# A change to a kernel

A Trainium2 kernel in raw Bass. Each change is traced through the code before it is run; then its result is given, and at the end why.

## The inputs

From the reference program:

~~~python
D_MODEL = 1024
BATCH = 1
SEQ = 512
DEPTH = 1
GRID_W = 64
CTX_LEN = 256
HEAD_DIM = 64
ATTN_Q_HEADS = 8
ATTN_KV_HEADS = 2
ATTN_GROUP = ATTN_Q_HEADS // ATTN_KV_HEADS
WINDOW = 128
ATTN_BLOCK = 128
ROPE_BASE = 10000.0
DN_HEADS = 8
DN_HEAD_DIM = 64
CONV_W = 3
CHUNK = 64
N_DIR = 2
D_FF = 4 * D_MODEL
EPS = 1e-6
NEG_INF = -1e30
ATTN_WIDTH = ATTN_Q_HEADS * HEAD_DIM
KV_WIDTH = ATTN_KV_HEADS * HEAD_DIM
DN_WIDTH = DN_HEADS * DN_HEAD_DIM
IN_SPLITS = (ATTN_WIDTH, KV_WIDTH, KV_WIDTH, DN_WIDTH, DN_WIDTH, DN_WIDTH, DN_WIDTH,
             N_DIR * DN_HEADS, N_DIR * DN_HEADS, D_MODEL, D_MODEL)
IN_WIDTH = 4 * DN_WIDTH + ATTN_WIDTH + 2 * KV_WIDTH + 2 * N_DIR * DN_HEADS + 2 * D_MODEL
DEPTH_2 = 2
POOL_WIDTH = 512
POOL_WINDOWS = (2, 4, 8, 16)
POOL_GROUPS = len(POOL_WINDOWS)
POOL_GC = POOL_WIDTH // POOL_GROUPS
N_HEADS = 4
V_DIM = 2 * HEAD_DIM
QK_WIDTH = N_HEADS * 2 * HEAD_DIM
ATTN_WIDTH_2 = N_HEADS * V_DIM
MIX_WIDTH = POOL_WIDTH + ATTN_WIDTH_2
def setup_inputs(seed=0):
    out = dict(first_inputs(seed))
    for name, value in second_inputs(seed + 1).items():
        if name != "x":
            out[name + "_2"] = value
    return out
def setup_inputs(seed=0):
    import zlib
    import numpy as np
    out = dict(_drawn_inputs(seed))
    spreads = {}
    factors = {'ctx': 3.89,
     'g_norm1': 2.672,
     'q_norm_g': 8.0,
     'k_norm_g': 8.0,
     'attn_sink': 8.0,
     'dn_norm_g': 5.29,
     'g_mix_2': 7.854,
     'g_mlp_2': 4.124,
     'lam_q2_2': 5.594,
     'g_subln_2': 22.165}
    for name, (base, spread) in spreads.items():
        noise = np.random.default_rng([zlib.crc32(name.encode()), seed]).standard_normal(out[name].shape)
        drawn = base * np.exp(spread * noise) if base else spread * noise
        out[name] = __import__('jax').numpy.asarray(drawn.astype(out[name].dtype))
    for name, factor in factors.items():
        out[name] = (out[name] * factor).astype(out[name].dtype)
    return out
~~~

## The kernel

This version passes the check below. Parts that the changes do not touch are left out, as marked.

~~~python
from contextlib import ExitStack
from itertools import cycle
import numpy as np
import concourse.bass as bass
from concourse import mybir
F32 = mybir.dt.float32
F32R = mybir.dt.float32r
BF16 = mybir.dt.bfloat16
ALU = mybir.AluOpType
ACT = mybir.ActivationFunctionType
AXX = mybir.AxisListType.X
P = 128
KT = 8
T = 512
TC = 256
# ... lines 16 to 37 left out
class Sig:
# ... lines 39 to 44 left out
    def also(self, name):
        self.at[name] = self.n
# ... lines 47 to 53 left out
class Banks:
# ... lines 55 to 59 left out
    def take(self, name, among=None, width=1):
        among = list(among or self.use)
        b = among[self.n % len(among)]
        self.n += 1
        old = {self.tenant[x] for x in range(b, b + width)} - {None}
        for x in range(b, b + width):
            self.tenant[x] = name
        self.at[name] = b
        return [s[o] for o in sorted(old, key=str) for s in self.by if o in s.at]
# ... lines 69 to 73 left out
def build(nc, I, out):
    ctx = ExitStack()
    with ctx:
# ... lines 77 to 81 left out
        acc = sig("tensor_done")
# ... lines 83 to 85 left out
        come = {n: sig(f"in_{n}") for n in ("par1", "ident", "x", "cx", "cst", "par2", "cs1", "cst2", "cx2", "rope", "wpl",
# ... lines 87 to 93 left out
        xT = sb("xT", [P, KT, T])
# ... lines 95 to 99 left out
        ones = sb("ones", [P, P])
        rs = sb("rs", [P, T])
        sq = sb("sq", [P, 2, T])
        mi = sb("mi", [P, 16])
        REST = 18432
        def region(names):
            st = ExitStack()
# ... lines 107 to 116 left out
        ps = Banks(psum, (act, dve))
# ... lines 118 to 128 left out
        def Q2(name, layer):
            a, w = po2[name]
            return par2[:, layer, a:a + w]
# ... lines 132 to 135 left out
        def of(tile, at=0, sl=slice(None)):
            return lambda k: pair(tile, at + k, sl)
# ... lines 138 to 232 left out
        final = {x[0]: n for n, x in enumerate(pieces)}
# ... lines 234 to 236 left out
        def sync_loads(e):
            for name, k, src, w, before in loads:
                if before in final:
                    e.wait_ge(*lo[final[before]])
# ... lines 241 to 277 left out
        def pe_tile(e, n, groups, kt=KT, middle=None):
            lhs = pe_piece(e, n)
            for i, (name, rhs, w, ready) in enumerate(groups):
                for t in ps.take(name):
                    e.wait_ge(*t)
                product(e, ps[name][:, 0:w], lhs, rhs, kt, name, ready, middle if i == len(groups) - 1 else None)
            acc.also(("used", n))
# ... lines 285 to 308 left out
        def act_silu_c(e, tag, c, u, waits):
# ... lines 310 to 314 left out
            e.activation(u, u, ACT.Exp, scale=-1.0).then_inc(*act())
# ... lines 316 to 345 left out
        def pe_ada_t(e, i):
            e.wait_ge(*act["ada", i])
            if i == 0:
                e.wait_ge(*come["ident"]["in"])
# ... lines 350 to 360 left out
        def dve_ada(e, i):
# ... lines 362 to 367 left out
            e.tensor_tensor(o, o, bias.rearrange("p (m o) -> p m o", o=1).to_broadcast([P, 4, 2]), ALU.add).then_inc(
                *dve(("mod", i)))
        def dve_gain(e, o, m, part_, j, g):
            e.scalar_tensor_tensor(o, m[:, part_ * 8:part_ * 8 + 8, j], 1.0, g, ALU.add, ALU.mult).then_inc(*dve())
        def act_square(e, tag, k, x, bufs):
            if k > 1:
                e.wait_ge(*dve[tag, "sum", k - 1])
            e.activation(bufs[min(k, 1)], x, ACT.Square).then_inc(*act((tag, "sq", k)))
        def dve_square_sum(e, tag, k, bufs):
            e.wait_ge(*act[tag, "sq", k])
            if k > 1:
                e.wait_ge(*dve[tag, "sum", k - 1])
            e.tensor_tensor(bufs[0], bufs[0], bufs[1], ALU.add).then_inc(*dve((tag, "sum", k)))
        def pe_stat(e, tag, n, bufs, among=None):
            for t in ps.take((tag, "st"), among):
                e.wait_ge(*t)
            e.wait_ge(*dve[tag, "sum", KT - 2])
            e.matmul(ps[tag, "st"][:, 0:n], ones[:, :], bufs[0], start=True, stop=False)
            e.wait_ge(*act[tag, "sq", KT - 1])
            e.matmul(ps[tag, "st"][:, 0:n], ones[:, :], bufs[1], start=False, stop=True).then_inc(*acc((tag, "st")))
        def act_root(e, name, o, src, scale):
            e.activation(o, src, ACT.Ln, scale=scale, bias=eps[0:o.shape[0], :]).then_inc(*act(name))
            e.wait_ge(*act.prev())
            e.activation(o, o, ACT.Exp, scale=-0.5).then_inc(*act((name, "root")))
        def act_rms(e, tag, n, o):
            e.wait_ge(*acc[tag, "st"])
            act_root(e, (tag, "st"), o, ps[tag, "st"][:, 0:n], 1.0 / 1024)
            act.also((tag, "rs"))
# ... lines 396 to 399 left out
        def act_norm(e, tag, bv, dst, bufs, ks=range(KT)):
            for k in ks:
                e.wait_ge(*dve[tag, "y", k])
                e.activation(dst[:, 0, k, :], bufs[k % 4], ACT.Identity, bias=bv(k)).then_inc(*act((tag, "hi", k)))
# ... lines 404 to 406 left out
        def dve_norm_steps(e, tag, x, r, av, bv, dst, bufs, stats=None):
            e.wait_ge(*act[stats or tag, "rs"])
            e.wait_ge(*dve.prev())
            for k in range(KT + 2):
# ... lines 411 to 416 left out
                if k >= 2:
                    e.wait_ge(*act[tag, "hi", k - 2])
                    e.scalar_tensor_tensor(dst[:, 1, k - 2, :], bufs[(k - 2) % 4], bv(k - 2),
                                           dst[:, 0, k - 2, :].bitcast(F32), ALU.add, ALU.subtract).then_inc(
                        *dve((tag, k - 2)))
        def act_head(e, name, dst, src, s, square, waits=()):
# ... lines 423 to 430 left out
            e.activation(s, src, ACT.Square).then_inc(*act(name))
# ... lines 432 to 439 left out
        def dve_head_scale(e, name, dst, g, r):
            e.wait_ge(*act[(name, "bd"), "root"])
            e.scalar_tensor_tensor(dst, dst, g, r, ALU.mult, ALU.mult).then_inc(*dve((name, "scaled")))
# ... lines 443 to 447 left out
        def dve_head_turn(e, name, n, dst, tables, r):
# ... lines 449 to 453 left out
            e.tensor_tensor(dst, dst, r, ALU.add).then_inc(*dve((name, "end")))
# ... lines 455 to 469 left out
        def pool_start(e):
            e.dma_start(par1[:, :], I["par1"]).then_inc(*come["par1"]("in", 16))
            e.dma_start(C("ident"), I["consts"][:, 0:128]).then_inc(*come["ident"]("in", 16))
            e.dma_start(xT[:, :, :], I["xT"]).then_inc(*come["x"]("in", 16))
            e.memset(ones[:, :], 1.0).then_inc(*pool("ones"))
# ... lines 475 to 477 left out
            e.dma_start(cx, I["ctxT"]).then_inc(*come["cx"]("in", 16))
            e.wait_ge(*raw_in[load_slot["ada", 3]]["ada", 3])
            e.dma_start(cst[:, 128:CW], I["consts"][:, 128:CW]).then_inc(*come["cst"]("in", 16))
            e.dma_start(cs1, I["rope1"]).then_inc(*come["cs1"]("in", 16))
            e.dma_start(par2[:, :, :], I["par2"]).then_inc(*come["par2"]("in", 16))
            e.wait_ge(*come["cx"]["in"])
            for k in range(KT):
                if k > 3:
                    e.wait_ge(*acc["c1", "st", k - 4])
# ... lines 487 to 489 left out
        def act_first_squares(e, ks):
            for k in ks:
                if k > 3:
                    e.wait_ge(*acc["x1", "st", k - 4])
                e.activation(bufs_x[k % 4], xT[:, k, :], ACT.Square).then_inc(*act(("x1", "sq", k)))
        def pe_first_sums(e, tag, sig_, ks):
            n, bufs = first_squares[tag]
            for k in ks:
# ... lines 498 to 500 left out
                e.wait_ge(*sig_[tag, "sq", k])
                e.matmul(ps[tag, "st"][:, 0:n], ones[:, :], bufs[k % 4], start=k == 0, stop=k == KT - 1).then_inc(
                    *acc((tag, "st", k)))
            acc.also((tag, "st"))
        def tensor_in(e):
# ... lines 506 to 508 left out
            e.wait_ge(*pool["ones"])
# ... lines 510 to 516 left out
        def scalar_in(e):
# ... lines 518 to 521 left out
            e.wait_ge(*come["x"]["in"])
# ... lines 523 to 538 left out
        def vector_in(e):
# ... lines 540 to 559 left out
            e.wait_ge(*come["cst"]["in"])
# ... lines 561 to 594 left out
        def tensor_qkv(e):
# ... lines 596 to 610 left out
            for m in range(4):
                pe_tile(e, 3 + m, [(("q", m), of(hh), T, None)])
                if m == 0:
                    pe_v_turn(e)
                    e.wait_ge(*come["cst"]["in"])
                    pe_head_sum(e, "k", T, sq[:, 0, :])
                    pe_head_sum(e, "kc", TC, s_kc)
                if m == 1:
                    e.wait_ge(*come["cs1"]["in"])
# ... lines 620 to 633 left out
        def act_conv(e, n, m, j, k, dst):
# ... lines 635 to 637 left out
            e.activation(dst, ps[n, m, k][:, 0:dst.shape[1]], ACT.Identity, scale=w[:, 12 + j:13 + j]).then_inc(
                *act(("conv", n, m, k)))
        def dve_conv(e, n, m, j, k, dst):
            w, src, c = Q("convw"), ps[n, m, k], dst.shape[1]
            e.wait_ge(*act["conv", n, m, k])
            e.scalar_tensor_tensor(dst[:, 1:c], src[:, 0:c - 1], w[:, j:j + 1], dst[:, 1:c], ALU.mult,
                                   ALU.add).then_inc(*dve())
            e.wait_ge(*dve.prev())
            e.scalar_tensor_tensor(dst[:, 0:c - 1], src[:, 1:c], w[:, 24 + j:25 + j], dst[:, 0:c - 1], ALU.mult,
                                   ALU.add).then_inc(*dve((n, m, k)))
# ... lines 648 to 650 left out
        def scalar_qkv(e):
# ... lines 652 to 660 left out
            for i, (name, x, n) in enumerate(ab_x):
                e.wait_ge(*acc[name])
                e.activation(x, ps[name][0:48, 0:n], ACT.Identity, bias=Q("dtb")[0:48, :]).then_inc(*act(name))
# ... lines 664 to 666 left out
                e.activation(ab_s[i], ab_s[i], ACT.Exp, scale=-1.0).then_inc(*act())
# ... lines 668 to 694 left out
        def vector_qkv(e):
# ... lines 696 to 701 left out
            for i, (name, x, n) in enumerate(ab_x):
# ... lines 703 to 706 left out
                e.scalar_tensor_tensor(x[0:32, :], x[0:32, :], 0.0, s[0:32, :], ALU.max, ALU.add).then_inc(
# ... lines 708 to 733 left out
        def meet(e, own, stage):
            own.also(("end", stage))
            for s in (acc, act, dve, pool):
                if s is not own or s is not acc:
                    e.wait_ge(*s["end", stage])
# ... lines 739 to 783 left out
        def pe_attention_scores(e, i):
# ... lines 785 to 787 left out
            e.wait_ge(*dve[("q", t4), "end"])
# ... lines 789 to 880 left out
        def act_silu(e, f):
# ... lines 882 to 885 left out
            else:
                e.wait_ge(*dve[("q", 3), "end"])
            e.activation(sg[f % 2][:, 0:dst.shape[1]], dst, ACT.Tanh).then_inc(*act(("silu", f)))
        def dve_silu(e, f):
            n, m, _, g, dst = flow(f)
            e.wait_ge(*act["silu", f])
            e.scalar_tensor_tensor(dst, sg[f % 2][:, 0:dst.shape[1]], 1.0, dst, ALU.add, ALU.mult).then_inc(
# ... lines 893 to 921 left out
        def dve_attention_weights(e, i):
# ... lines 923 to 925 left out
            e.tensor_tensor(su, su, es, ALU.add).then_inc(*dve())
# ... lines 927 to 930 left out
        def dve_masks(e):
            e.wait_ge(*lo[final[load_before["att"]]])
# ... lines 933 to 1002 left out
        def vector_gates(e):
            e.wait_ge(*acc["gate"])
            e.wait_ge(*dve[("q", 3), "end"])
            e.tensor_copy(rs[:, 0:192], ps_gate()).then_inc(*dve("gate"))
# ... lines 1007 to 1083 left out
        def dve_unit_scale(e, i):
            n, _, _, _, x = flow(unit[i])
            e.wait_ge(*act[("l2", i), "root"])
# ... lines 1087 to 1247 left out
        def pe_gate_tile(e, m, middle=None):
# ... lines 1249 to 1306 left out
        def vector_delta(e):
# ... lines 1308 to 1311 left out
            e.wait_ge(*(lo[final[before]] if before in final else acc[before]))
# ... lines 1313 to 1323 left out
        def dve_step(e, s, step):
            A, V, Xt, IT = tA[s % 2], tV[s % 2], tXt[s % 3], tIT[s % 3]
            latent = s >= 4
            if step == "differences":
# ... lines 1328 to 1330 left out
                e.tensor_tensor(by_way(A), by_way(sD), masks("mstrict"), ALU.add).then_inc(*dve(("E", s)))
# ... lines 1332 to 1377 left out
            elif step == "d":
                if s < LAST:
                    e.wait_ge(*acc["d", s])
                    e.wait_ge(*dve["Sg", s])
                    e.tensor_tensor(sS, sS, head8(("d", s)), ALU.add).then_inc(*dve(("d", s)))
                    dve.also(("S", s))
                if latent:
                    e.wait_ge(*acc["io", s])
                    e.tensor_tensor(sT2, sT2, head8(("io", s)), ALU.add).then_inc(*dve(("io", s)))
# ... lines 1387 to 1418 left out
        def gpsimd_delta(e):
            before = load_before["scr"]
            e.wait_ge(*(lo[final[before]] if before in final else acc[before]))
            e.memset(heads(sS), 0.0).then_inc(*pool("S"))
            for step, s in events:
# ... lines 1424 to 1438 left out
                elif step == "d" and s >= 4:
                    e.wait_ge(*dve["io", s])
                    for d in range(2):
# ... lines 1442 to 1444 left out
                        else:
                            e.wait_ge(*pool["o", 15 - s])
                            e.tensor_tensor(o, o, half(sT2, d), ALU.add).then_inc(*pool(("o", s)))
                elif step == "z5" and s == LAST:
                    e.wait_ge(*acc["scr2"])
                    e.dma_start(cb1, I["c1"]).then_inc(*come["cb"]("c1", 16))
# ... lines 1451 to 1455 left out
            e.dma_start(cst[:, CW - CW2:CW], I["consts2"]).then_inc(*come["cst2"]("in", 16))
# ... lines 1457 to 1471 left out
        def tensor_merge(e):
# ... lines 1473 to 1475 left out
            for r in range(4):
                for t in ps.take(("yd", r)):
                    e.wait_ge(*t)
                e.wait_ge(*dve["of"])
# ... lines 1480 to 1498 left out
        def scalar_merge(e):
# ... lines 1500 to 1515 left out
            for mt in range(8):
# ... lines 1517 to 1520 left out
                e.activation(sq[:, 0, :], ps["ga", mt], ACT.Sigmoid).then_inc(*act(("ga", mt)))
                e.wait_ge(*acc["gd", mt])
                e.activation(sq[:, 1, :], ps["gd", mt], ACT.Sigmoid).then_inc(*act(("gd", mt)))
                e.wait_ge(*dve["u", mt])
                e.activation(yy[:, 0, mt, :], sq[:, 0, :], ACT.Copy).then_inc(*act(("yy", mt)))
            table(e, SET_EXP_LN)
        def vector_merge(e):
# ... lines 1528 to 1533 left out
            e.wait_ge(*act["of", "root"])
            e.tensor_tensor(of_o, of_o, ssum.rearrange("p (x o) -> p x o", o=1).to_broadcast([P, 32, 64]),
                            ALU.mult).then_inc(*dve("of"))
# ... lines 1537 to 1553 left out
            for mt in range(8):
# ... lines 1555 to 1561 left out
                e.tensor_tensor(sq[:, 0, :], sq[:, 0, :], ps["ba", mt], ALU.mult).then_inc(*dve(("ba", mt)))
# ... lines 1563 to 1565 left out
                e.tensor_tensor(sq[:, 1, :], sq[:, 1, :], ps["bd", mt], ALU.mult).then_inc(*dve(("bd", mt)))
                e.wait_ge(*dve.prev())
                e.tensor_tensor(sq[:, 0, :], sq[:, 0, :], sq[:, 1, :], ALU.add).then_inc(*dve(("u", mt)))
                e.wait_ge(*act["yy", mt])
                e.tensor_tensor(yy[:, 1, mt, :], sq[:, 0, :], yy[:, 0, mt, :].bitcast(F32), ALU.subtract).then_inc(
# ... lines 1571 to 1575 left out
        SQX = [sq[:, i, :] for i in range(2)]
        SQC = [rs[:, 0:TC], rs[:, TC:T]]
        def dve_residual(e, name, x, mt, w, gain):
            e.wait_ge(*acc[name])
            e.scalar_tensor_tensor(x[:, mt, 0:w], ps[name][:, 0:w], gain, x[:, mt, 0:w], ALU.mult, ALU.add).then_inc(
# ... lines 1581 to 1584 left out
        def gate_col(md, part_, mt, j):
            return md[:, part_ * 8 + mt, j:j + 1]
# ... lines 1587 to 1598 left out
        def vector_out1(e):
            e.wait_ge(*dve["ada1"])
            for m in range(8):
                split_lo(e, first["out0"] + m + 2)
                dve_residual(e, ("out", m), xT, m, T, gate_col(mod, 2, m, 0))
                if 0 < m < KT - 1:
                    dve_square_sum(e, "x2", m, SQX)
        def modulation(l, at, n, at_weights, share):
# ... lines 1607 to 1613 left out
            def gpsimd(e):
                e.dma_start(cb, I["c2"]).then_inc(*come["cb"](l, 16))
# ... lines 1616 to 1620 left out
            def scalar(e):
                for i, _ in enumerate(act_silu_c(e, tag, cb, u, [come["cb"][l]])):
# ... lines 1623 to 1625 left out
            def vector(e):
                silu = dve_silu_c(e, tag, cb, u, cb, [come["cb"][l]])
                todo = list(enumerate(jobs))
                for half in range(128):
# ... lines 1630 to 1632 left out
                    for i, (t, j) in todo[:n_ops]:
                        e.wait_ge(*wada_in[t % n][l, t])
                        e.wait_ge(*dve["modulated", l, jobs[i - 1]] if i else dve[tag])
                        e.tensor_tensor_reduce(junk, w[t % n], cb[:, j * 1024:j * 1024 + 1024], 1.0,
                                               Q2("bada", l)[:, t:t + 1], ALU.mult, ALU.add,
                                               mods[:, 1 + l, t, j:j + 1]).then_inc(*dve(("modulated", l, (t, j))))
                        if i == len(jobs) - 1:
                            dve.also(("mods", l))
                            if l:
                                dve.also("ada_slot")
# ... lines 1643 to 1645 left out
                assert not todo
            return gpsimd, scalar, vector
        def dve_gains2(e, l):
            md = mods[:, 1 + l, :, :]
            e.wait_ge(*dve["mods", l])
            dve_gain(e, A1, md, 1, 0, Q2("gmix", l))
            dve_gain(e, A1c, md, 1, 1, Q2("gmix", l))
# ... lines 1653 to 1659 stand in the diff
            def tensor(e, ready):
                beside = aside[3](e) if aside and len(aside) > 3 else iter(())
                for j, h, hid, x, w, bufs, bank in by_size:
                    n = start("u", 0)
                    pe_tiles(e, [n, n + 1], [(tag, "u", 0, m, j) for m in range(2)], of(h), w, by_feature, ready[j])
                for m in range(2):
                    acc.also(("used", start("u", 0) + m))
                for q in range(4):
                    for m in range(8):
                        next(beside, None)
                        if m + 8 * q < 2:
                            continue
                        pe_tile(e, start("u", q) + m, [((tag, "u", q, m, j), of(h), w, None)
                                                       for j, h, hid, x, w, bufs, bank in rows_])
# ... lines 1674 to 1679 stand in the diff
                                middle=(lambda: pe_row_stat(e, (tag, "s"), rows_[1])) if end and len(rows_) > 1 else None)
                        if q == 2 and m == 7:
                            ps.use = range(8 - len(rows_))
                pe_row_stat(e, (tag, "s"), rows_[0])
            def scalar(e, norm):
                e.wait_ge(*dve[norm, KT - 1])
                beside = aside[1](e) if aside else iter(())
                for q in range(4):
                    for m in range(8):
                        split_hi(e, start("u", q) + m + 2)
                        for j, h, hid, x, w, bufs, bank in rows_:
                            r = sq[:, (m + j) % 2, 0:w]
                            e.wait_ge(*acc[tag, "u", q, m, j])
                            i = (8 * q + m) * len(rows_) + j
                            if i > 1:
                                e.wait_ge(*dve[tag, "r", i - 1])
                            e.activation(r, ps[tag, "u", q, m, j][:, 0:w], ACT.Relu).then_inc(
                                *act((tag, "u", q, m, j)))
                            e.wait_ge(*dve[tag, "r2", i])
                            e.activation(hid[:, 0, m, :], r, ACT.Copy).then_inc(*act((tag, "hid", q, j, m)))
# ... lines 1700 to 1706 stand in the diff
                        next(beside, None)
            def vector(e):
                beside = aside[2](e) if aside else iter(())
                for q in range(4):
                    for m in range(8):
                        split_lo(e, start("u", q) + m + 2)
                        for row in rows_:
                            j, h, hid, x, w, bufs, bank = row
                            r = sq[:, (m + j) % 2, 0:w]
                            i = (8 * q + m) * len(rows_) + j
                            e.wait_ge(*act[tag, "u", q, m, j])
                            e.tensor_tensor(r, r, r, ALU.mult).then_inc(*dve((tag, "r2", i)))
                            if row is rows_[0]:
                                next(beside, None)
                            e.wait_ge(*act[tag, "hid", q, j, m])
                            e.tensor_tensor(hid[:, 1, m, :], r, hid[:, 0, m, :].bitcast(F32), ALU.subtract).then_inc(
                                *dve(((tag, "hid", q, j), m)))
                            dve.also((tag, "r", i))
                        next(beside, None)
# ... lines 1726 to 1731 stand in the diff
                            dve_residual(e, (tag, "d", q, m, j), x, m, w, gate_col(md, 5, m, j))
# ... lines 1733 to 1739 stand in the diff
        mod_l0 = modulation(0, ar[:, 9216:13312], 3, ar[:, 13312:16384],
                            lambda n: (0, 0) if n >= 56 else (0, 2) if n // 8 % 2 else (1, 1))
        mod_l1 = modulation(1, ada_slot, 1, ada_slot[:, 3072:4096], lambda n: (0, 2 if n < 24 else 1 if n < 56 else 0))
        rs_c2 = ar[:, 8192:8448]
        bufs_c2 = [ar2[:, 11264 + 256 * i:11520 + 256 * i] for i in range(4)]
        CS, CN = ("c2", "s"), ("c2", "n")
# ... lines 1746 to 1749 left out
        def tensor_beside0(e):
# ... lines 1751 to 1753 left out
            for t in ps.take("lam"):
                e.wait_ge(*t)
            e.wait_ge(*dve["lam"])
            e.matmul(ps["lam"][:, 0:4], ones[:, :], lam, start=True, stop=True).then_inc(*acc("lam"))
        def scalar_beside0(e):
# ... lines 1759 to 1761 left out
            e.wait_ge(*come["cx2"]["in"])
            for k in range(KT):
                act_square(e, CS, k, ctx2[:, k, :], SQC)
# ... lines 1765 to 1767 left out
            act_rms(e, CS, TC, rs_c2)
# ... lines 1769 to 1776 left out
        def vector_beside0(e):
            norm = dve_norm_steps(e, CN, ctx2, rs_c2, lambda k: col(A1c, k), shift_c2, hc2, bufs_c2, CS)
            for half, _ in enumerate(mod_l0[2](e)):
# ... lines 1780 to 1785 left out
                if n == 15:
                    for l in range(2):
                        lv_ = Q2("lam", l).rearrange("p (i q) -> p i q", i=2)
                        e.tensor_tensor(lam[:, l, :], lv_[:, :, 0], lv_[:, :, 1], ALU.mult).then_inc(*dve("lam"))
                        e.tensor_scalar(gs2[:, l:l + 1], Q2("gsub", l), 1.0 - lam_init[l], None, ALU.mult).then_inc(
                            *dve(("gs", l)))
                if n == 24:
# ... lines 1793 to 1795 left out
                    for l in range(2):
                        e.tensor_scalar(nlam2[:, l, :], nlam2[:, l, :], -lam_init[l], None, ALU.add).then_inc(
# ... lines 1798 to 1803 left out
        mlp0 = mlp_streams("m0", mod, [(0, hh, gg, xT, T, SQX, 7)], beside0)
        def gpsimd_mlp0(e):
            e.wait_ge(*acc["out", 7])
            e.dma_start(ctx2[:, :, :], I["ctxT2"]).then_inc(*come["cx2"]("in", 16))
# ... lines 1808 to 1811 left out
        def scalar_mlp0(e):
            act_rms(e, "x2", T, rs[:, :])
            act_norm(e, "x2", shift2(mod, 0), hh, bufs_2)
            mlp0[1](e, "x2")
        def vector_mlp0(e):
            dve_norm(e, "x2", xT, rs[:, :], gain2, shift2(mod, 0), hh, bufs_2)
            mlp0[2](e)
        def second(l):
            last = l == 1
            md = mods[:, 1 + l, :, :]
# ... lines 1822 to 1838 left out
            shift = lambda j: lambda k: md[:, k, j:j + 1]
            both_streams = lambda name, m: [((l, name, m, j), of((hh, hc2)[j]), (T, TC)[j], None)
                                            for j in streams_of(name)]
            jobs = [(kind, qb, t4) for t4 in range(4) for kind in range(1 if last else 2) for qb in range(2 if kind else 4)]
            nj = len(jobs)
            e_buf = [soft[:, i * 768:(i + 1) * 768] for i in range(2)]
            e_second = soft[:, 1536:2304]
            p_t = soft[:, 2304:3072].rearrange("p (j q) -> p j q", j=6)
            streams_of = lambda name: range(2 if name == "k" or not last else 1)
            flows = [(name, m, j) for name, m in (("k", 2), ("q", 2), ("k", 3), ("q", 3), ("u", 2), ("u", 1), ("u", 0))
                     for j in streams_of(name)]
# ... lines 1850 to 1856 stand in the diff
                    act_rms(e, cs, TC, rsc2)
                    act_norm(e, tc, shift(1), hc2, bufs_c2, range(0, 3))
                act_rms(e, xs, T, rs[:, :])
                if l:
                    act_norm(e, tc, shift(1), hc2, bufs_c2, range(3, KT))
                act_norm(e, tx, shift(0), hh, bufs_x2)
            def vector_head(e):
# ... lines 1864 to 1866 left out
                dve_norm(e, tx, xT, rs[:, :], lambda k: col(A1, k), shift(0), hh, bufs_x2, xs)
            def gpsimd_head(e):
                e.wait_ge(*dve["mods", l])
                e.wait_ge(*acc[xs, "st"])
                e.dma_start(rope, I["rope2"]).then_inc(*come["rope"](l, 16))
                e.dma_start(wpl, I["w_pool"][l]).then_inc(*come["wpl"](l, 16))
# ... lines 1873 to 1878 left out
            def pe_turn(e, name, m):
                if (name, m) == ("k", 0):
                    e.wait_ge(*come["cst2"]["in"])
                pe_head_turn(e, (l, name, m, 0), T, rope_dst(name, m), "perm2", act[l, name, m, 0])
            def tensor_in2(e):
                ps.use = range(8)
                n = tile_piece[l, "u", 3]
                cn = [(i, (l, name, m, 1)) for i, (name, m) in enumerate((("u", 3), ("k", 0), ("q", 0)))
                      if name == "k" or not last]
                pe_tiles(e, [n + i for i, _ in cn], [name for _, name in cn], of(hc2), TC,
                         [(i, k) for k in range(KT) for i in range(len(cn))], tc)
                pe_tiles(e, [n, n + 1], [(l, "u", 3, 0), (l, "k", 0, 0)], of(hh), T, by_feature, tx)
                for i in range(2):
                    acc.also(("used", n + i))
                pe_tiles(e, [n + 2], [(l, "q", 0, 0)], of(hh), T, [(0, k) for k in range(KT)], tx)
                acc.also(("used", n + 2))
                pe_turn(e, "k", 0)
                n = first[f"in{l}v"]
                for kh in range(4):
# ... lines 1898 to 1900 left out
                    for i in range(6):
                        if kh == 0:
                            for t in ps.take((l, "v", i)):
# ... lines 1904 to 1919 left out
                e.wait_ge(*come["wpl"][l])
# ... lines 1921 to 1931 left out
            def act_keep(e, name, m, j):
                e.wait_ge(*acc[l, name, m, j])
                e.activation(ctx_dst(name, m) if j else rope_dst(name, m), ps[l, name, m, j][:, 0:(T, TC)[j]],
                             ACT.Identity, scale=0.125 if name == "q" else 1.0).then_inc(*act((l, name, m, j)))
# ... lines 1936 to 1970 left out
            def gpsimd_in2(e):
                e.wait_ge(*lo[final[load_before[f"mix{l}"]]])
# ... lines 1973 to 1975 left out
            def dve_pool_sums(e, m, j):
# ... lines 1977 to 1980 left out
                elif j:
                    e.wait_ge(*lo[final[load_before[f"att{l}"]]])
                else:
                    e.wait_ge(*act[tc, "hi", KT - 1])
                for i in range(m + 1):
# ... lines 1986 to 1989 left out
                    e.tensor_tensor(two[:, 0:L], cur[:, 0:L], cur[:, 1 << i:(1 << i) + L], ALU.add).then_inc(
# ... lines 1991 to 2007 left out
            def dve_turn_sin(e, name, m):
                e.wait_ge(*acc[(l, name, m, 0), "pm"])
                e.wait_ge(*dve.prev())
                e.tensor_tensor(rs[:, :], ps[(l, name, m, 0), "pm"], rope[:, 1, :], ALU.mult).then_inc(
                    *dve(((l, name, m, 0), "pm")))
            def dve_turn_cos(e, name, m):
# ... lines 2014 to 2016 left out
                e.tensor_tensor(x, x, rs[:, :], ALU.add).then_inc(*dve(((l, name, m, 0), "end")))
            def vector_in2(e):
                n = tile_piece[l, "u", 3]
                split_lo(e, n + 4)
                e.wait_ge(*come["rope"][l])
# ... lines 2022 to 2038 left out
            def steps2():
# ... lines 2040 to 2072 left out
                            put("split", n + 1, tile_piece[l, name, m] + 3)
# ... lines 2074 to 2086 left out
                end = max(n for n, mine in enumerate(steps) if mine)
# ... lines 2088 to 2158 left out
            def pe_product2(e, what, a, b):
# ... lines 2160 to 2169 left out
                else:
# ... lines 2171 to 2176 left out
                    e.matmul(o, ones[:, :], diagonal(b), start=False, stop=True).then_inc(*acc((l, "n2", a, b)))
# ... lines 2178 to 2194 left out
            def tensor_attention2(e):
                for i in range(6):
                    e.wait_ge(*act[l, "v", i])
                e.wait_ge(*dve[(l, "q", 0, 0), "end"])
                for i, parts, at in steps2():
                    if i + 1 < nj:
                        kind, qb, t4 = jobs[i + 1]
                        for name in "kq":
                            e.wait_ge(*dve[(l, name, t4, 0), "end"])
# ... lines 2204 to 2232 left out
            def act_soft2(e, i, p):
                n = cols_of(i)
                nm0, su0, nm1, su1, _, _ = small2(i)
                e.wait_ge(*dve[l, "m2", i, p])
# ... lines 2237 to 2257 left out
            def act_head_square(e, t4, kind):
# ... lines 2259 to 2261 left out
                e.activation(squares[kind], head_out2(t4, kind), ACT.Square).then_inc(*act((l, "osq", t4, kind)))
            def act_head_root2(e, t4, kind):
                e.wait_ge(*acc[l, "n2", t4, kind])
                e.activation(squares[kind], ps[l, "n2", t4, kind][:, 0:(T, TC)[kind]], ACT.Ln,
                             scale=1.0 / 128).then_inc(*act((l, "n2", t4, kind)))
                e.wait_ge(*act.prev())
                e.activation(squares[kind], squares[kind], ACT.Exp, scale=-0.5).then_inc(*act((l, "root2", t4, kind)))
# ... lines 2269 to 2277 left out
            def scalar_attention2(e):
                e.wait_ge(*lo[final[load_before[f"att{l}"]]])
# ... lines 2280 to 2307 left out
            def dve_weights2(e, i):
# ... lines 2309 to 2319 left out
                e.scalar_tensor_tensor(e0, e1, ratio, e0, ALU.mult, ALU.add).then_inc(*dve((l, "w2", i)))
# ... lines 2321 to 2362 left out
            def tensor_out2(e):
                pe_out_tiles(e, [(1, k) for k in OK[0:6]] + [(i, k) for k in OK[6:8] for i in range(2)])
                n = first[f"o{l}0"]
                for m in range(2):
                    if not last:
                        pe_tiles(e, [n + m], [(l, "out", m, 1)], of(hc2), TC, [(0, k) for k in range(KT)], (l, "mixlo", 1))
                    acc.also(("used", n + m))
                for m in range(2, 8):
                    end = m == 7 and not last
                    pe_tile(e, n + m, [((l, "out", m, j), of(h), w, None)
                                       for j, h, hid, x, w, bufs, bank in out_rows[::-1 if end else 1]],
                            middle=(lambda: pe_row_stat(e, (l, "so"), out_rows[1])) if end else None)
                pe_row_stat(e, (l, "so"), out_rows[0])
            def scalar_out2(e):
                split_hi(e, first[f"o{l}0"] + 1)
                meet(e, act, (l, "attention"))
                for m in range(8):
                    split_hi(e, first[f"o{l}0"] + m + 2)
                    for j, h, hid, x, w, bufs, bank in out_rows[::-1 if m == 7 else 1]:
                        e.wait_ge(*dve[l, "out", m, j])
                        act_square(e, (l, "so", j), m, x[:, m, 0:w], bufs)
            def vector_out2(e):
                split_lo(e, first[f"o{l}0"] + 1)
                meet(e, dve, (l, "attention"))
                for m in range(8):
                    split_lo(e, first[f"o{l}0"] + m + 2)
                    for j, h, hid, x, w, bufs, bank in out_rows[::-1 if m == 7 else 1]:
                        dve_residual(e, (l, "out", m, j), x, m, w, gate_col(md, 2, m, j))
# ... lines 2391 to 2393 left out
            r_out = rs[:, :], rsc2
            def tensor_mlp(e):
                ps.use = range(8)
                up_down[0](e, [(l, "mx", 0), (l, "mx", 1)])
            def scalar_mlp(e):
                norm_c = lambda ks: act_norm(e, (l, "mx", 1), shift2(md, 1), hc2, bufs_m[1], ks)
                if not last:
                    act_rms(e, (l, "so", 1), TC, rsc2)
                    norm_c(range(0, 3))
                act_rms(e, (l, "so", 0), T, rs[:, :])
                if not last:
                    norm_c(range(3, KT))
                act_norm(e, (l, "mx", 0), shift2(md, 0), hh, bufs_m[0])
                up_down[1](e, (l, "mx", 0))
            def vector_mlp(e):
                for j, h, hid, x, w, bufs, bank in out_rows[::-1]:
                    dve_norm(e, (l, "mx", j), x, r_out[j], gains[j], shift2(md, j), h, bufs_m[j], (l, "so", j))
                up_down[2](e)
            def gpsimd_mlp(e):
                meet(e, pool, (l, "attention"))
                if l == 0:
                    e.wait_ge(*acc[load_before["ada_slot"]])
                    mod_l1[0](e)
            return ([tensor_in2, tensor_attention2, tensor_out2, tensor_mlp],
                    [scalar_head, scalar_in2, scalar_attention2, scalar_out2, scalar_mlp],
# ... lines 2419 to 2435 stand in the diff
                stage(e)
            tensor_mlp0(e)
            acc.also("mlp0")
            for stages in second_block:
                for stage in stages[0]:
                    stage(e)
        def scalar_program(e):
            for stage in (scalar_in, scalar_qkv, scalar_attention, scalar_unit, scalar_delta,
                          scalar_merge, scalar_out1):
                stage(e)
            scalar_mlp0(e)
            act.also("mlp0")
# ... lines 2448 to 2454 stand in the diff
                stage(e)
            vector_mlp0(e)
            dve.also("mlp0")
            for stages in second_block:
# ... lines 2459 to 2465 stand in the diff
            gpsimd_delta(e)
            gpsimd_mlp0(e)
# ... lines 2468 to 2473 stand in the diff
        def restart():
            for s in sigs:
                s.n = 0
            done["hi"] = done["lo"] = 0
            ps.restart()
        dry = Counting()
        for program in (tensor_program, scalar_program, vector_program, gpsimd_program, sync_program):
# ... lines 2481 to 2613 left out
~~~

## The check

Each version is built for the chip and then run in the instruction-level simulator with its race detector on. The run must end, and the outputs must be finite and agree with the reference within bounds. A version can fail by a data race, a semaphore race, a deadlock, NaN or inf, wrong values, a read of memory that it has not written, or a refusal by the build. The simulator fills memory that was never written with NaN and refuses most reads of bytes that still belong to an earlier tile.

## Change 1, to the kernel above

~~~diff
--- before.py
+++ after.py
@@ -1653,7 +1653,8 @@
             dve_gain(e, A2, md, 4, 0, Q2("gmlp", l))
             if l == 0:
                 dve_gain(e, A2c, md, 4, 1, Q2("gmlp", l))
-        def mlp_streams(tag, md, rows_, aside=None):
+        TOKENS = (slice(0, TC), slice(TC, T))
+        def mlp_streams(tag, md, rows_, aside=None, final=False):
             def start(way, q):
                 return first[f"{tag}{way}{2 * q}"]
             by_size = rows_[::-1]
@@ -1674,6 +1675,12 @@
                     for m in range(8):
                         next(beside, None)
                         end = q == 3 and m == 7
+                        if end and final:
+                            hid = rows_[0][2]
+                            pe_tile(e, start("d", q) + m, [((tag, "d", q, m, t), of(hid, 0, TOKENS[t]), TC, None)
+                                                           for t in range(2)], middle=lambda: pe_end_stat(e, 0))
+                            pe_end_stat(e, 1)
+                            return
                         pe_tile(e, start("d", q) + m,
                                 [((tag, "d", q, m, j), of(hid), w, (tag, "hid", q, j) if m == 0 else None)
                                  for j, h, hid, x, w, bufs, bank in (by_size if end else rows_)],
@@ -1700,7 +1707,9 @@
                         next(beside, None)
                     for m in range(8):
                         split_hi(e, start("d", q) + m + 2)
-                        if q == 3:
+                        if final and q == 3:
+                            act_end(e, m, split=m == 7)
+                        elif q == 3:
                             for j, h, hid, x, w, bufs, bank in (by_size if m == 7 else rows_):
                                 e.wait_ge(*dve[tag, "d", q, m, j])
                                 act_square(e, (tag, "s", j), m, x[:, m, 0:w], bufs)
@@ -1726,6 +1735,9 @@
                     for m in range(8):
                         split_lo(e, start("d", q) + m + 2)
                         next(beside, None)
+                        if final and q == 3 and m == 7:
+                            dve_end_residual(e)
+                            return
                         for j, h, hid, x, w, bufs, bank in (by_size if q == 3 and m == 7 else rows_):
                             if q:
                                 e.wait_ge(*dve[tag, "d", q - 1, m, j])
@@ -1733,7 +1745,40 @@
                             if q == 3 and 0 < m < KT - 1:
                                 dve_square_sum(e, (tag, "s", j), m, bufs)
                         next(beside, None)
+            def pe_end_stat(e, t):
+                for x in ps.take((tag, "st", t), (7,) if t == 0 else None):
+                    e.wait_ge(*x)
+                o, (total, square) = ps[tag, "st", t][:, 0:TC], SQX
+                e.wait_ge(*dve[(tag, "s", 0), "sum", KT - 2])
+                e.matmul(o, ones[:, :], total[:, TOKENS[t]], start=True, stop=False)
+                e.wait_ge(*act[tag, "sq7", t])
+                e.matmul(o, ones[:, :], square[:, TOKENS[t]], start=False, stop=True).then_inc(*acc((tag, "st", t)))
+            def act_end(e, m, split):
+                if not split:
+                    e.wait_ge(*dve[tag, "d", 3, m, 0])
+                    act_square(e, (tag, "s", 0), m, xT[:, m, :], SQX)
+                    if m == KT - 2:
+                        e.wait_ge(*act[(tag, "s", 0), "sq", m])
+                        for k in range(KT - 1):
+                            e.activation(xT[:, k, :], xT[:, k, :], ACT.Identity, scale=gfin(k)).then_inc(
+                                *act((tag, "gained", k)))
+                    return
+                for t in range(2):
+                    e.wait_ge(*dve[tag, "d", 3, m, t])
+                    if t == 0:
+                        e.wait_ge(*dve[(tag, "s", 0), "sum", KT - 2])
+                    e.activation(SQX[1][:, TOKENS[t]], xT[:, m, TOKENS[t]], ACT.Square).then_inc(*act((tag, "sq7", t)))
+                    e.wait_ge(*acc[tag, "st", t])
+                    act_root(e, (tag, "st", t), rs[:, TOKENS[t]], ps[tag, "st", t][:, 0:TC], 1.0 / 1024)
+            def dve_end_residual(e):
+                for t in range(2):
+                    e.wait_ge(*dve[tag, "d", 2, 7, 0])
+                    e.wait_ge(*acc[tag, "d", 3, 7, t])
+                    x = xT[:, 7, TOKENS[t]]
+                    e.scalar_tensor_tensor(x, ps[tag, "d", 3, 7, t][:, 0:TC], gate_col(md, 5, 7, 0), x, ALU.mult,
+                                           ALU.add).then_inc(*dve((tag, "d", 3, 7, t)))
             return tensor, scalar, vector
+        gfin = lambda k: Q2("gfin", 0)[:, k:k + 1]
         gain2 = lambda k: col(A2, k)
         shift2 = lambda md, j: lambda k: md[:, 24 + k, j:j + 1]
         bufs_2 = mod_bufs(T, ar[:, 8192:9216])
@@ -1850,7 +1895,7 @@
             out_rows = [(0, hh, None, xT, T, SQX, 7)] + ([] if last else [(1, hc2, None, ctx2, TC, SQC, 6)])
             bufs_m = mod_bufs(T, ar2[:, 9216:10240]), [ar2[:, 256 * i:256 * i + 256] for i in range(4)]
             rows_ = [(0, hh, g2, xT, T, SQX, 7)] + ([] if last else [(1, hc2, gc2, ctx2, TC, SQC, 6)])
-            up_down = mlp_streams(f"m{l + 1}", md, rows_, None if last else mod_l1)
+            up_down = mlp_streams(f"m{l + 1}", md, rows_, None if last else mod_l1, last)
             def scalar_head(e):
                 split_hi(e, tile_piece[l, "u", 3] + 2)
                 if l:
@@ -2419,17 +2464,31 @@
                     [vector_head, vector_in2, vector_attention2, vector_out2, vector_mlp],
                     [gpsimd_head, gpsimd_in2, gpsimd_mlp])
         second_block = [second(0), second(1)]
-        def scalar_final(e):
-            act_rms(e, ("m2", "s", 0), T, rs[:, :])
+        def scaled(t, k0, k1):
+            x = xT[:, k0:k1, TOKENS[t]]
+            return x, rs[:, TOKENS[t]].rearrange("p (o n) -> p o n", o=1).to_broadcast([P, k1 - k0, TC])
         def vector_final(e):
-            e.wait_ge(*act[("m2", "s", 0), "rs"])
-            for k in range(KT):
-                e.scalar_tensor_tensor(xT[:, k, :], xT[:, k, :], Q2("gfin", 0)[:, k:k + 1], rs[:, :], ALU.mult,
-                                       ALU.mult).then_inc(*dve("out"))
+            e.wait_ge(*act["m2", "gained", 6])
+            for t in range(2):
+                e.wait_ge(*act[("m2", "st", t), "root"])
+                x, r = scaled(t, 3, 7)
+                e.tensor_tensor(x, x, r, ALU.mult).then_inc(*dve(("out", t, 0)))
+                x = xT[:, 7, TOKENS[t]]
+                e.wait_ge(*dve["m2", "d", 3, 7, t])
+                e.scalar_tensor_tensor(x, x, gfin(7), rs[:, TOKENS[t]], ALU.mult, ALU.mult).then_inc(*dve(("out", t)))
+        def gpsimd_final(e):
+            e.wait_ge(*act["m2", "gained", 2])
+            for t in range(2):
+                e.wait_ge(*act[("m2", "st", t), "root"])
+                x, r = scaled(t, 0, 3)
+                e.tensor_tensor(x, x, r, ALU.mult).then_inc(*pool(("out", t)))
         def sync_out(e):
-            e.wait_ge(*dve["end"])
-            e.dma_start(out, xT[:, :, :]).then_inc(*come["out"]("out", 16))
-            e.wait_ge(*come["out"]["out"])
+            for t in range(2):
+                e.wait_ge(*dve["out", t])
+                e.dma_start(out[:, 3:8, TOKENS[t]], xT[:, 3:8, TOKENS[t]]).then_inc(*come["out"](("vector", t), 16))
+                e.wait_ge(*pool["out", t])
+                e.dma_start(out[:, 0:3, TOKENS[t]], xT[:, 0:3, TOKENS[t]]).then_inc(*come["out"](("gpsimd", t), 16))
+            e.wait_ge(*come["out"]["gpsimd", 1])
         def tensor_program(e):
             for stage in (tensor_in, tensor_qkv, tensor_attention, tensor_unit, tensor_delta,
                           tensor_merge, tensor_out1):
@@ -2448,7 +2507,6 @@
             for stages in second_block:
                 for stage in stages[1]:
                     stage(e)
-            scalar_final(e)
         def vector_program(e):
             for stage in (vector_in, vector_qkv, vector_attention, vector_unit, vector_delta,
                           vector_merge, vector_out1):
@@ -2459,7 +2517,6 @@
                 for stage in stages[2]:
                     stage(e)
             vector_final(e)
-            dve.also("end")
         def gpsimd_program(e):
             pool_start(e)
             meet(e, pool, "unit")
@@ -2468,6 +2525,7 @@
             for stages in second_block:
                 for stage in stages[3]:
                     stage(e)
+            gpsimd_final(e)
         def sync_program(e):
             sync_loads(e)
             sync_out(e)
~~~

### Trace

1. Hunks in diff order.
 - `TOKENS` is added; `mlp_streams` gains `final=False`, a local name only.
 - `tensor`: for q=3, m=7 and final, two 256-column groups `(tag,"d",3,7,t)`, then `pe_end_stat` 0 (as `middle`) and 1, then `return`.
 - `scalar`: `act_end` replaces the square at q=3.
 - `vector`: `dve_end_residual` at q=3, m=7, then `return`.
 - New helpers touch bank 7 and rotating banks, `SQX`, `xT`, `rs`, and, among others, keys `sq7`, `gained`, `(tag,"st",t)` and `(tag,"d",3,7,t)`.
 - `mlp_streams` is called with `last`.
 - `scalar_final` is removed. `vector_final` is rewritten with keys `("out",t,0)` and `("out",t)` on `dve`; `gpsimd_final` uses `("out",t)` on `pool`.
 - `sync_out` issues four DMAs. `dve.also("end")` is removed.

2. Does `final` shadow the dictionary `final` where that is needed? The printed closures of `mlp_streams` use it only as a flag. `split_lo`, `split_hi` and `sync_loads` are defined outside and see the dictionary. For m0 and m1 the flag is False, so their paths are unchanged.

3. PSUM banks. `rows_` has one row in m2, so after q=2, m=7 `ps.use = range(7)`. Call the counter n at the last tile. Group 0 takes bank n%7, group 1 takes (n+1)%7, stat 0 takes bank 7 through `(7,)` and moves the counter to n+3, and stat 1 takes (n+3)%7. All four differ. While PE writes group 1, VectorE reads group 0's bank and ScalarE reads bank 7. No collision there.

4. Could PE and ScalarE wait on each other at the tail? PE finishes group 0, and VectorE makes `("m2","d",3,7,0)`. ScalarE waits for that and for sum 6, then writes `sq7` 0. PE inside group 1 waits for sum 6 and `sq7` 0, then signals st 0. ScalarE roots half 0 and waits for residual 1, which needs group 1 only. Then come `sq7` 1, PE stat 1 and root 1. No cycle in this part.

5. In-place gain: `e.activation(xT[:, k, :], xT[:, k, :], ACT.Identity, scale=gfin(k))` for k 0 to 6, issued at m=6 after `dve[tag,"d",3,6,0]` and after square 6 completed. VectorE's sum reads `SQX` only, and its next write is `xT[:,7,...]`. Disjoint. `sq7` 0 overwrites `SQX[1]` after sum 6, its last reader. PE reads `total` after the same sum, and nothing rewrites it. Closed.

6. Final multiply. VectorE takes k 3..6 and 7, GpSimd takes 0..2. Both wait for `gained` (6 or 2) and the root of their half. `rs` halves are written by ScalarE before each root signal. GpSimd operands are all SBUF, so legal. The product over k=7 waits for residual t. No overlapping writes.

7. Output DMAs share one semaphore: totals 16, 32, 48, 64. The Trainium skill's page "DMA: Bandwidth & Descriptors" warns that intermediate values on a shared semaphore do not show which DMA landed. The only wait is on the last count, 64, which needs all four complete. Closed.

8. Are the new names unique? `vector_final` ends with `then_inc(*dve(("out", t)))`, and `sync_out` waits `dve["out", t]`. In `vector_out1` stands `dve_residual(e, ("out", m), xT, m, T, ...)` for m 0..7. Which key does `dve_residual` register? Its last argument line is left out, but `scalar_out2` waits `dve[l, "out", m, j]` after `dve_residual(e, (l, "out", m, j), ...)`, and `act_end` waits `dve[tag,"d",3,m,0]` likewise. So the key is the name passed, here `("out", 0)` to `("out", 7)`. Names `("out",0)` and `("out",1)` are thus registered twice on `dve`: once at the first block's output and once at the very end of the kernel.

9. Is a second registration refused or kept apart? `also` does `self.at[name] = self.n`, a plain overwrite. In `vector_beside0` `dve("lam")` is called for l=0 and l=1 with one name, so a repeated name in a call is accepted and the later value stands. The body of the call is left out, but the passing kernel relies on this.

10. Which value do early waits get? The programs run dry with `Counting()`, then `restart()` sets only `s.n = 0` on each signal, resets `done` and restarts `ps`; the printed lines do not clear `at`. The tensor program comes first, so its waits on VectorE must take values recorded by the dry pass. After that pass `dve.at["out",0]` and `dve.at["out",1]` hold the counts from `vector_final`. The old code used `dve("out")`, a different key from any tuple.

11. Who uses those keys early? `dve_residual` reads `ps[name]`, so PE took banks under `("out",0)` and `("out",1)` in `tensor_out1`. When the rotation reaches these banks again, `take` finds tenant `("out",0)` and returns `s[o]` for `act` and `dve` where it is registered. PE then waits for VectorE's final-multiply count. The first block's squares need residual m too, though those waits in `scalar_out1` are left out.

12. Follow that wait. The final count comes after `vector_final`, which needs `act[("m2","st",t),"root"]`, which needs PE's m2 statistics. PE stands at a take no later than shortly after `tensor_out1`, before m2. VectorE then runs out of products in mlp0 and waits for PE. The cycle is PE → VectorE's last multiply → ScalarE → PE. It holds on every schedule, since in-order queues and a semaphore that only rises give no other way past.

13. Weighing: the tail arithmetic, banks and DMAs hold by steps 3 to 7. The name collision of `("out", t)` on `dve` is certain on any schedule and stops the machine long before the new tail. The remaining doubt is the unseen body of the signal class. The forecast is a deadlock, with PE waiting to reuse the bank of `("out",0)` or `("out",1)`, or ScalarE waiting sooner for the same key.

Verdict before the run: it deadlocks (chance of passing: 5 in 100).

### Result

The version deadlocked.

~~~text
DeadlockException: Deadlock detected!
simulate(): machine quiescent with 11 timeline(s) still parked — deadlock:
  Core 0: DVE waits for ACT, ACT waits for DVE.
  Core 0: DVE is stuck at I-19296 (TensorTensor, kernel.py:260): piece_hi (Sem100) is 50 and must be >= 51. ACT I-23540 (Activation, kernel.py:253) would add 1, but comes 2 instructions after I-23537, where ACT is stuck; 244 more instructions would add to it.
  Core 0: ACT is stuck at I-23537 (Activation, kernel.py:375): vector_done (Sem104) is 708 and must be >= 1912. DVE I-19298 (TensorScalarPtr, kernel.py:1580) would add 1, but comes 1 instruction after I-19296, where DVE is stuck; 1205 more instructions would add to it.
  Core 0: SP is stuck at I-26595 (DMACopy, kernel.py:244): piece_lo (Sem101) is 50 and must be >= 51. DVE I-19296 (TensorTensor, kernel.py:260) would add 1, but DVE is stuck at it; 244 more instructions would add to it.
  Core 0: PE is stuck at I-7115 (EventSemaphore, just before kernel.py:270): piece_hi (Sem100) is 50 and must be >=
~~~

## Trying a fix

Steps 8 to 13 found it: ScalarE's wait for 1912 at line 375, with `vector_done` at 708, fits the final `("out", 0)`: 708 + 1 + 1205 gives 1914 in all, and two registrations follow it. The last multiplies need a name of their own.

~~~diff
--- before.py
+++ after.py
@@ -2476,5 +2476,5 @@
                 x = xT[:, 7, TOKENS[t]]
                 e.wait_ge(*dve["m2", "d", 3, 7, t])
-                e.scalar_tensor_tensor(x, x, gfin(7), rs[:, TOKENS[t]], ALU.mult, ALU.mult).then_inc(*dve(("out", t)))
+                e.scalar_tensor_tensor(x, x, gfin(7), rs[:, TOKENS[t]], ALU.mult, ALU.mult).then_inc(*dve(("m2", "scaled", t)))
         def gpsimd_final(e):
             e.wait_ge(*act["m2", "gained", 2])
@@ -2485,5 +2485,5 @@
         def sync_out(e):
             for t in range(2):
-                e.wait_ge(*dve["out", t])
+                e.wait_ge(*dve["m2", "scaled", t])
                 e.dma_start(out[:, 3:8, TOKENS[t]], xT[:, 3:8, TOKENS[t]]).then_inc(*come["out"](("vector", t), 16))
                 e.wait_ge(*pool["out", t])
~~~

With the new name, `("out", 0)` and `("out", 1)` keep the first block's counts, so ScalarE's squares and bank reuse wait for the first residuals only. No instruction or count moves. The remaining risk is a fault in the tail that the deadlock hid, in the half tiles, the in-place gains or the output DMAs. Steps 3 to 7 support banks, order and totals there, so a pass is likely. Chance of passing: 85 in 100.

The patched version passed the check.

The pass confirms that separate names end the deadlock, and the tail ran clean in the simulator; the patched version was not run on a chip. The patch cures the fault: it adds no order and gives up no overlap and no part of the change. VectorE's instructions and increments stay where they were; only the count that a wait on `("out", 0)` or `("out", 1)` takes changes. Line 375 is the `ACT.Square` of `act_square`, which supports "ScalarE's squares"; the caller in `scalar_out1` is left out.

## Why change 1 failed

A name on a signal stands for one count: `self.at[name] = self.n` keeps the last registration, and a wait built from an earlier dry pass takes that one, whichever producer was meant.

Before the change `dve("out")` was a plain string, so it could not meet the tuples of `vector_out1`.

The Trainium skill's "Debugging Trainium Hangs" names unsatisfiable semaphore waits as a hang cause, so a chip would hang too (not run).

The trace in hindsight. The forecast was right. Steps 8 to 10 decided it: one name registered twice on `dve`, and waits built from the later value.

Step 12 is false in "PE stands at a take no later than shortly after `tensor_out1`" and "VectorE then runs out of products in mlp0". PE and VectorE are both stuck waiting for `piece_hi`, VectorE just ahead of a `dve_residual` multiply. Its "The cycle is PE → VectorE's last multiply → ScalarE → PE" is not the one reported: ScalarE waits at line 375 for 1912, and VectorE waits for the `piece_hi` increment that ScalarE makes two instructions later. Step 13's alternative, "ScalarE waiting sooner for the same key", fits the message.

Steps 8 to 10 rested on left-out lines of `dve_residual` and of the signal class; the late count in ScalarE's wait, and the pass once only the `dve` name was changed, bear them out. The patched version settles the tail of steps 3 to 7 in the simulator only.

To carry over. When a change adds a signal name to a registry filled by a dry pass, check every other producer on that same signal, tuples built from loop variables included, and see which count the waits on a shared name would take.
